# A change to a kernel

A Trainium2 kernel in raw Bass. Each change is traced through the code before it is run; then its result is given, and at the end why.

## The inputs

From the reference program:

~~~python
D_MODEL = 1024
BATCH = 1
SEQ = 256
DEPTH = 1
PLE_DIM = 256
D_POOL = 512
POOL_WINDOWS = (2, 4, 8, 16)
N_POOL_GROUPS = len(POOL_WINDOWS)
POOL_GROUP = D_POOL // N_POOL_GROUPS
D_ATTN = D_MODEL - D_POOL
N_HEADS = 8
HEAD_DIM = D_ATTN // N_HEADS
MOBA_BLOCK = 256
MOBA_TOPK = 3
Q_CHUNK = 32
NUM_BUCKETS = 32
MAX_DISTANCE = 128
D_FF = 2816
CONV_WIDTH = 3
EPS = 1e-6
D_IN = D_POOL + 3 * D_ATTN
DEPTH_2 = 2
N_MEM = 256
N_MIXERS = 3
HEAD_DIM_2 = 64
MIX_HEADS = 12
MIX_WIDTH = MIX_HEADS * HEAD_DIM_2
XA_HEADS = 4
XA_WIDTH = XA_HEADS * HEAD_DIM_2
OUT_IN = MIX_WIDTH + XA_WIDTH
ROPE_THETA = 500000.0
ROT_DIM = HEAD_DIM_2 // 4
LN_EPS = 1e-5
RMS_EPS = 1e-6
DEEPNORM_ALPHA = (2.0 * DEPTH_2) ** 0.25
DEEPNORM_BETA = (8.0 * DEPTH_2) ** -0.25
NSA_KV_HEADS = 4
NSA_GROUP = MIX_HEADS // NSA_KV_HEADS
NSA_KV_WIDTH = NSA_KV_HEADS * HEAD_DIM_2
CMP_LEN = 32
CMP_STRIDE = 16
CMP_HIDDEN = 128
SEL_BLOCK = 64
SEL_TOPK = 16
WINDOW = 512
NSA_QBLOCK = 32
MLA_Q_RANK = 256
def setup_inputs(seed=0):
    out = dict(first_inputs(seed))
    for name, value in second_inputs(seed + 1).items():
        if name != "x":
            out[name + "_2"] = value
    return out
def setup_inputs(seed=0):
    import zlib
    import numpy as np
    out = dict(_drawn_inputs(seed))
    spreads = {}
    factors = {'conv_b': 3.584,
     'nsa_cmp_pe_2': 6.227,
     'mla_q_norm_2': 8.0,
     'mla_kv_norm_2': 8.0,
     'moe_b_grp_2': 6.314,
     'moe_b_exp_2': 8.0}
    for name, (base, spread) in spreads.items():
        noise = np.random.default_rng([zlib.crc32(name.encode()), seed]).standard_normal(out[name].shape)
        drawn = base * np.exp(spread * noise) if base else spread * noise
        out[name] = __import__('jax').numpy.asarray(drawn.astype(out[name].dtype))
    for name, factor in factors.items():
        out[name] = (out[name] * factor).astype(out[name].dtype)
    return out
~~~

## The kernel

This version passes the check below. Parts that the changes do not touch are left out, as marked.

~~~python
from contextlib import ExitStack
import numpy as np
import concourse.bass as bass
from concourse import mybir
F32 = mybir.dt.float32
F32R = mybir.dt.float32r
I32 = mybir.dt.int32
ALU = mybir.AluOpType
ACT = mybir.ActivationFunctionType
AX = mybir.AxisListType
T, D = 256, 1024
KC = 8
# ... lines 13 to 22 left out
def two_pi_parts():
    parts, rest = [], 2.0 * np.pi
    for _ in range(4):
        m, e = np.frexp(rest)
        p = np.ldexp(np.floor(m * 512.0) / 512.0, e)
        parts.append(float(p))
# ... lines 29 to 49 left out
        np.float32(500000.0) ** (-np.arange(0, 16, 2, dtype=np.float32) / np.float32(16)),
        np.float32(10000.0) ** (-np.arange(0, 32, 2, dtype=np.float32) / np.float32(32)),
    ]).astype(np.float32)
    end = np.arange(NCMP) * 16 + 31
    t = np.arange(256)
    cok = (end[None, :] <= t[:, None]).astype(np.float32).reshape(2, 128, NCMP).transpose(1, 0, 2)
    rank = np.array([4.0, 3.0, 2.0, 1.0], np.float32)
    row = np.concatenate([inv, cnt.reshape(-1), rank])
    row = np.broadcast_to(row, (128, row.size))
    return np.ascontiguousarray(np.concatenate(
        [ident, causal, np.ascontiguousarray(cok).reshape(128, 30), row,
         1024.0 * ident - (p < np.arange(128)[None, :]).astype(np.float32), np.ones((128, 128), np.float32),
         np.broadcast_to(-np.arange(CAP, dtype=np.float32), (128, CAP)),
         p - np.broadcast_to(CAP * (np.arange(32) // 4 % 4), (128, 32))], axis=1), np.float32), onehot
C_ID, C_MASK, C_COK, C_INV, C_CNT, C_RANK, C_UP, C_ONE, C_IOTA, C_TOK = 0, 128, 384, 414, 438, 502, 506, 634, 762, 794
C_ALL = C_TOK + 32
BLOCKS = [("g", 0), ("u", 0)]
for _p in range(1, 8):
    BLOCKS += [("g", _p), ("d", _p - 1), ("u", _p)]
BLOCKS.append(("d", 7))
NEAR = 4
NHALF = 22
# ... lines 72 to 82 stand in the diff
        self.fills, self.drains, self.at, self.turn, self.size = [0] * 8, [0] * 8, {}, 0, {}
        self.turn_side = 0
    def plan(self, stage, n, banks, own=True):
        self.size[stage] = n
        for i in range(n):
            b = banks[i % len(banks)]
            self.at[stage, i] = (b, self.fills[b], self.drains[b])
            self.fills[b] += own
            self.drains[b] += 1
    def work(self, stage, n, own=True):
        self.plan(stage, n, [(self.turn + i) % 4 for i in range(4)], own)
        self.turn = (self.turn + n) % 4
    def side(self, stage, n):
        self.plan(stage, n, [4 + (self.turn_side + i) % 4 for i in range(4)])
        self.turn_side = (self.turn_side + n) % 4
    def ap(self, stage, i):
        return self.psum[self.at[stage, i][0]]
    def free(self, stage, i):
        b, _, d = self.at[stage, i]
        return self.evac_sem[b], d
    def full(self, stage, i):
        b, f, _ = self.at[stage, i]
# ... lines 105 to 129 left out
def build(nc, ins, out, const, onehot, scratch):
    ctx = ExitStack()
    with ctx:
        def sb(name, shape, dt=F32):
            return ctx.enter_context(nc.sbuf_tensor(name, shape, dt))
        def sem(name):
            return ctx.enter_context(nc.semaphore(name))
# ... lines 137 to 155 left out
        s_s, s_mx, s_ex, s_nm, s_pv = (sem(f"s_{n}") for n in ("s", "mx", "ex", "nm", "pv"))
# ... lines 157 to 169 left out
        psum = [ctx.enter_context(nc.psum_tensor(f"ps{i}", [128, 512], F32)) for i in range(8)]
        B = Banks(psum, [sem(f"s_full{i}") for i in range(8)], [sem(f"s_evac{i}") for i in range(8)])
        slots = []
        for i in range(5):
            if i == 3:
                with ExitStack() as same:
                    pieces = [[same.enter_context(nc.sbuf_tensor(f"{n}{j}", [128, 1024], F32R))
                               for n in ("phi", "plo")] for j in range(4)]
            slots.append(sb(f"w{i}", [128, 4096]))
        x = sb("x", [128, 2, D])
        sb("line_gap", [128, 48])
        with ExitStack() as same:
            hTr, yTr = (same.enter_context(nc.sbuf_tensor(n, [128, KC, T], F32R)) for n in ("hTr", "yTr"))
        hT = sb("hT", [128, KC, T])
        yT = sb("yT", [128, KC, T])
        with ExitStack() as same:
            z_r = same.enter_context(nc.sbuf_tensor("z_r", [128, KC, T], F32R))
        z = sb("z", [128, 2, D])
        cst = sb("cst", [128, C_ALL])
        colv = sb("colv", [128, 128])
        gain_rows = sb("gain_rows", [128, 2 * D])
        gains = [gain_rows[:, i * D:i * D + D] for i in range(2)]
        with ExitStack() as same:
            h2h, h2l = (same.enter_context(nc.sbuf_tensor(n, [128, NJ, T], F32R)) for n in ("h2h", "h2l"))
# ... lines 194 to 199 stand in the diff
        small = sb("small", [128, 1448])
        spare = sb("spare", [128, 2048])
        with ExitStack() as same:
            one_hots = same.enter_context(nc.sbuf_tensor("one_hots", [128, 2, 4, 2, CAP], F32R))
        mkT = sb("mkT", [128, 2, 2, T])
        with ExitStack() as same:
            hots = same.enter_context(nc.sbuf_tensor("hots", [128, 2, T], F32R))
        mv = sb("mv", [128, 2, 2, T])
        wge = sb("wge", [128, 2, KC, 20])
        bge = sb("bge", [128, 2, 20])
        with ExitStack() as same:
            turn_gate = same.enter_context(nc.sbuf_tensor("turn_gate", [128, 192], F32R))
        w2c = sb("w2c", [128, 2, 64])
        sb("turn_gate_end", [128, 64])
        ident = cst[:, C_ID:C_ID + 128]
        mask = cst[:, C_MASK:C_MASK + 256]
        cok = cst[:, C_COK:C_COK + 30].rearrange("p (t n) -> p t n", t=2)
        inv = cst[:, C_INV:C_INV + 24]
        sm_at, ar_at = [0], [0]
        def sm(n):
            a = small[:, sm_at[0]:sm_at[0] + n]
            sm_at[0] += n
# ... lines 222 to 356 left out
        def unit(name, parts, m=0, n=0):
# ... lines 358 to 360 left out
            units.append(dict(parts=parts, parts_so_far=before + len(parts), pieces=(len(piece), len(piece) + n)))
            for j in range(n):
                piece.append((u, j, m))
# ... lines 364 to 392 left out
        for c in range(2):
            by_cols(f"pg{c}", ins["w_ple_gate"][0], c * 512, 512)
        for c in (1, 2, 0):
            by_cols(f"n{c}", w_n, c * 512, 512)
        unit("cmp", [(lambda a, kv=kv: a[:, kv * 2048:kv * 2048 + 2048].rearrange("p (c h) -> p c h", c=16),
                      ins["nsa_cmp_w1_2"][0, kv].rearrange("(c p) h -> p c h", p=128)) for kv in range(2)])
        by_cols("n4", w_n, 2048, 420)
        by_cols("n3", w_n, 1536, 512)
        unit("n5", [cols(w_n, KC, 2468, 128)], KC * 128, 1)
        by_cols("oa0", w_o2[0], 0, 512)
        by_cols("oa1", w_o2[0], 512, 512)
        by_cols("m0", w_m, 0, 416)
        by_cols("m1", w_m, 416, 256)
        by_cols("ob0", w_o2[1], 0, 512)
        unit("uq", [(lambda a: a[:, 0:2304].rearrange("p (c n) -> p c n", c=2),
                     ins["mla_w_uq_2"][0].rearrange("(c p) n -> p c n", p=128))])
        unit("ukv", [(lambda a: a[:, 0:1536], ins["mla_w_ukv_2"][0])])
        by_cols("ob1", w_o2[1], 512, 512)
        def slot_of(name):
            return slots[name_of[name] % 3]
        def loaded(name):
            u = name_of[name]
# ... lines 415 to 427 stand in the diff
        def used(p, c):
            return s_pc, 2 * p + 1 + c
        def half_number(kind, p, ee, ab):
            return 4 * BLOCKS.index((kind, p)) + 2 * ab + ee
        def expert(p, ee):
            return 4 * (2 * (p % 2) + ee) + p // 2
        def half_source(i, n):
            (kind, p), ab, ee = BLOCKS[n // 4], n // 2 % 2, n % 2
            w = ins[{"g": "moe_w_gate_2", "u": "moe_w_up_2", "d": "moe_w_down_2"}[kind]][i, expert(p, ee)]
            if kind == "d" and p == 7:
                return w[:, ab * 512:(ab + 1) * 512].rearrange("(c p) n -> p c n", p=128)
            if kind == "d":
                return w[ab * 256:(ab + 1) * 256, :].rearrange("(p c) n -> p (c n)", c=2)
            return w[ab * 512:(ab + 1) * 512, :].rearrange("(j p c) n -> p j (c n)", p=128, c=NEAR)
        def projected(t, c, n):
            return pjA[:, t, c * 512:c * 512 + n] if c < 3 else pjB[:, t, c * 512 - PJ_B:c * 512 - PJ_B + n]
        def x_block(t, k):
            hf, q = k // NEAR, k % NEAR
            return x[:, t, 512 * hf + q:512 * hf + 512:NEAR]
        def logit_block(i, k):
            at = (i * KC + k) * 20 - LOGITS_AT[i]
            return wge[:, :, :, :].rearrange("p i k n -> p (i k n)")[:, at:at + 128]
# ... lines 450 to 467 left out
        def home(i, n):
            if n < NHALF:
                return FIRST[i][n]
            often = [h for h in FIRST[i] if h not in ONCE[i]]
# ... lines 472 to 476 left out
        def many_order(i):
            at_h = {n: FIRST[i][n] for n in range(NHALF)}
# ... lines 479 to 481 left out
            loads.append((MOVED, late, NHALF - 1))
            busy = sorted(n for n, h in at_h.items() if h not in ONCE[i])
            for n in range(NHALF - 1, 96):
                old = busy.pop(0)
                at_h[n] = at_h[old]
                loads.append((n, at_h[n], old))
                busy.append(n)
# ... lines 489 to 567 left out
        def pair_jobs(heads, make, p0=0):
            jobs = []
            for p in range(heads // 2):
                for t in range(2):
                    for half in range(2):
                        j = make(2 * p + half, t)
                        j.update(t=t, half=half, pair=p0 + p)
                        jobs.append(j)
# ... lines 576 to 607 left out
        for jobs in attn:
            for j in jobs:
                j.update(J=count, q0=tiles[-1], todo=[(q, s) for q, sp in enumerate(j["S"]) for s in range(sp[2] // 128)])
                tiles.append(tiles[-1] + len(j["S"]))
# ... lines 612 to 620 left out
        def sync_program(e):
# ... lines 622 to 624 left out
            def consumed(name):
                if name in stage_of:
                    return B.full(*stage_of[name])
                return s_cut, units[name_of[name]]["pieces"][1]
# ... lines 629 to 701 left out
                    for n, h in zip(range(TWICE, 96), homes):
                        e.dma_start(halves[i][h].rearrange("p (c n) -> p c n", n=512)[:, :, at],
                                    half_source(i, n)[:, :, at]).then_inc(s_tail if piece else s_wh[h], 16)
            def same_count(i, path):
                for h in range(NHALF):
                    less = max(loads_of[i][h]) - loads_of[i][h][path]
                    if less:
                        e.sem_inc(s_wh[h], 16 * less)
            def expert_loads(i, held, after):
                s = s_m[i]
                for n in FREED[i]:
                    if i == 0 and n == 1:
                        e.wait_ge(*B.full("qt", 2))
                    elif i == 0 and n == 2:
                        e.wait_ge(*consumed(held[0]))
                    elif i == 0 and n == 4:
                        e.wait_ge(*B.full("pt", 5))
                    elif i == 0 and n == 10:
                        e.wait_ge(*consumed(held[1]))
                    elif i == 1 and n in (1, 3):
                        e.wait_ge(*consumed(held[n // 2]))
                    elif i == 1 and n == 5:
# ... lines 724 to 734 stand in the diff
                    elif n == 20:
                        e.wait_ge(*B.full(f"xr{i}1", 1))
                        for t in range(2):
                            e.wait_ge(s_x[t], 4 + 2 * i)
                    elif n == 21:
                        e.wait_ge(*B.full(f"lg{i}1", 0))
                    expert_half(i, FIRST[i].index(n))
                e.wait_ge(s_most, i + 1)
                n = e.value_load(most_i, min_val=0, max_val=T)
                before[i] = nc.cur_bb
                e.br_cond(n <= CAP, f"few{i}_sp", f"many{i}_sp")
                nc.switch_bb(f"few{i}_sp", before[i])
                for n in range(NHALF, TWICE):
                    e.wait_ge(s["wf"], half_done(half_before(i, n)))
                    expert_half(i, n)
                e.wait_ge(s["wf"], max(half_done(half_before(i, n)) for n in range(TWICE, 96)))
                last_halves(i, [home(i, n) for n in range(TWICE, 96)])
                if after:
                    e.wait_ge(s["wf"], last_use(2, 3))
                    load(after[0], False)
                    e.wait_ge(s["wf"], last_use(10, 11))
                    load(after[1], False)
# ... lines 757 to 762 left out
            expert_loads(0, ("n5", "oa0", "oa1"), ("m0", "m1", "ob0"))
# ... lines 764 to 773 left out
            for i in range(2):
                nc.switch_bb(f"many{i}_sp", before[i])
                s, after = s_m[i], (("m0", "m1", "ob0"), ())[i]
                e.wait_ge(s_wh[many_loads[i][NHALF][1]], 16 * (loads_before(i, many_loads[i][NHALF][1]) + 1))
                for n, h, old in many_loads[i][NHALF:]:
# ... lines 779 to 781 left out
                    elif kind == "d":
# ... lines 783 to 795 left out
        def tensor_program(e):
# ... lines 797 to 844 left out
            def memory_beside(i, step):
# ... lines 846 to 848 left out
                pc = cut(first_piece("mv0" if i else "mk0") + j)
# ... lines 850 to 860 left out
            def cut(p):
                e.wait_ge(s_cut, p + 1)
                return [a[:, 0:piece[p][2]] for a in pieces[place_of(p)]]
            def tok3_steps(bks, pair, n, p0, steps, each=2, rows=None, ready=None):
                for j in steps:
                    pc = cut(p0 + j)
# ... lines 867 to 883 left out
            def feat3(stage, i0, pair, n, chunk, p0, turned=None):
                bks = [claim(stage, i0 + c) for c in range(2)]
                for j in range(4):
# ... lines 887 to 889 left out
                    pc = cut(p0 + j)
# ... lines 891 to 912 left out
            def out_proj(stage, pair, p0, rows=None, begun=False):
# ... lines 914 to 918 left out
                for t in range(2):
                    for j in range(4):
                        pc = cut(p0 + 4 + j)
# ... lines 922 to 926 left out
                        elif t == 1:
# ... lines 928 to 935 left out
            def attention(a):
# ... lines 937 to 940 left out
                for u in range(n + 4):
# ... lines 942 to 952 left out
                                ins_ = e.matmul(psum[2 * (u % 2) + j["half"]][:, q * 256:q * 256 + w], lq, kk,
                                                start=True, stop=True)
                        ins_.then_inc(s_s, 2)
                    if a == 0 and u == n:
                        e.wait_ge(s_small, 16 * 7)
                    if a == 0 and n <= u <= n + 1:
                        mixed(a, u - 2, (2 * (u - n), 2 * (u - n) + 1))
                    if u == 4:
                        if a == 1:
                            await_empty("pt")
                        keep_on(psum[7], (0, 4, 3)[a])
                    if a == 1 and u == 1:
                        e.wait_ge(s_pcn, 2)
                        turn_shares(range(4))
                    if a == 1 and u == 2:
                        turn_shares(range(4, 6))
                    if 3 <= u <= n + 2:
                        for i in (2 * u - 6, 2 * u - 5):
                            j = jobs[i]
                            bk = claim(f"t{a}", i)
                            e.wait_ge(s_nm, j["J"] + 1)
                            for o, (q, s) in enumerate(j["todo"]):
# ... lines 975 to 981 stand in the diff
                        memory_beside(0, u)
                    if a == 0 and 5 <= u < 9:
                        memory_beside(1, u - 5)
                    if u >= 4:
                        two = jobs[2 * u - 8:2 * u - 6]
                        t = two[0]["t"]
                        if t == 0:
                            claim(f"o{a}", two[0]["pair"])
                        ob = B.ap(f"o{a}", two[0]["pair"])
                        for i in (2 * u - 8, 2 * u - 7):
                            e.wait_ge(*B.empty(f"t{a}", i))
                        mm = [[(j["v"][q][s], Tr[j["J"] % 4][:, o * 128:o * 128 + 128]) for o, (q, s) in enumerate(j["todo"])]
                              + j.get("extra", []) for j in two]
                        for o in range(len(mm[0])):
                            for j, m in zip(two, mm):
                                hp = j["half"] * 64
                                ins_ = e.matmul(ob[hp:hp + 64, t * 128:t * 128 + 128], *m[o], start=(o == 0),
                                                stop=(o == len(m) - 1))
                        ins_.then_inc(s_pv, 2)
            e.wait_ge(s_id, 16)
            e.wait_ge(s_gain, 16)
            bk = claim("g0", 0)
# ... lines 1004 to 1053 left out
            def down_rows(j, outs):
                pc = cut(p0 + j)
# ... lines 1056 to 1063 left out
            for t in range(2):
                for j in range(NJ - 4, NJ):
# ... lines 1066 to 1068 left out
                    elif t == 1:
# ... lines 1070 to 1156 left out
            bk, pc = claim("xh", 0), cut(first_piece("n5"))
# ... lines 1158 to 1168 left out
            out_proj("oa", (yTr, hTr), first_piece("oa0"), begun=2)
# ... lines 1170 to 1217 left out
            def few_tokens(i, s):
                def gather(m, hf):
# ... lines 1220 to 1222 left out
                    elif hf == 0:
                        e.wait_ge(s["pl"], m)
                    for b in range(2):
# ... lines 1226 to 1228 left out
                        elif m:
# ... lines 1230 to 1315 left out
                for p in range(8):
# ... lines 1317 to 1330 left out
                    elif p:
# ... lines 1332 to 1399 left out
            for j in range(4):
                pc = cut(p0 + j)
# ... lines 1402 to 1457 left out
            out_proj("ob", (yTr, hTr), first_piece("ob0"), begun=3)
# ... lines 1459 to 1468 left out
        def vector_program(e):
# ... lines 1470 to 1486 left out
            def cut(p0, p1):
                for p in range(p0, p1):
                    u, j, m = piece[p]
                    phi, plo = pieces[place_of(p)]
                    e.wait_ge(s_cast, p + 1)
                    e.tensor_tensor(plo[:, 0:m], slots[u % 3][:, j * m:j * m + m], phi[:, 0:m].bitcast(F32),
                                    ALU.subtract).then_inc(s_cut)
# ... lines 1494 to 1554 left out
            def attention(a, out_dst):
                jobs = attn[a]
                n = len(jobs) // 2
                for u in range(n + 5):
# ... lines 1559 to 1574 left out
                    if 3 <= u <= n + 2:
                        i = 2 * u - 5
                        J, w = jobs[i]["J"], 128 * len(jobs[i]["todo"])
                        e.wait_ge(*B.full(f"t{a}", i))
                        if J >= 4:
                            e.wait_ge(s_pv, J - 3)
                        e.tensor_copy(Tr[J % 4][:, 0:w], B.ap(f"t{a}", i)[:, 0:w]).then_inc(B.sem_empty(f"t{a}", i))
                    if 5 <= u and jobs[2 * u - 9]["t"]:
                        p = jobs[2 * u - 9]["pair"]
                        low(f"o{a}", p, hTr[:, out_dst + p, :], B.ap(f"o{a}", p)[:, 0:256], yTr[:, out_dst + p, :])
                    if 1 <= u <= n:
                        two = jobs[2 * u - 2:2 * u]
                        nq = len(two[0]["S"])
                        ms = unit_stats(two[0]["J"] // 2)
                        e.wait_ge(s_ex, tiles[two[1]["J"] + 1])
                        gates = two[0].get("gates")
                        if gates is None:
                            e.reciprocal(ms[:, 2, 0:2 * nq], ms[:, 1, 0:2 * nq]).then_inc(s_rc)
                        else:
                            own.step(e.reciprocal(ms[:, 2, 0:2 * nq], ms[:, 1, 0:2 * nq]))
                            settle()
                            r4 = ms[:, 2, :].rearrange("p (h q) -> p h q", h=2)
                            e.tensor_tensor(r4, r4, gates, ALU.mult).then_inc(s_rc)
# ... lines 1598 to 1603 stand in the diff
                    if a == 0 and n <= u <= n + 1:
                        for g in (2 * (u - n), 2 * (u - n) + 1):
                            low("mix", g, hTr[:, g, :], B.ap("mix", g)[:, 0:256], yTr[:, g, :], colv[:, PSC + g:PSC + g + 1])
            e.wait_ge(s_id, 16)
            for t in range(2):
                e.wait_ge(s_sq, t + 1)
                inverse_root(rstd[:, t:t + 1], sq[:, t:t + 1], 1e-6, 1.0 / D)
                e.tensor_scalar(z[:, t, 0:128], ident, rstd[:, t:t + 1], None, ALU.mult).then_inc(s_z)
                if t == 0:
                    evac("g0", 0, first_gain, B.ap("g0", 0)[:, 0:8])
            e.wait_ge(*B.empty("g0", 0))
            def gained_low(c, t):
                e.wait_ge(s_hi, hi.next())
                for q in range(4):
                    kc, at = 4 * c + q, slice(t * 128, t * 128 + 128)
                    ins_ = e.scalar_tensor_tensor(yTr[:, kc, at], B.ap("h1", 2 * c + t)[:, q * 128:q * 128 + 128],
                                                  first_gain[:, kc:kc + 1], hTr[:, kc, at].bitcast(F32), ALU.mult,
                                                  ALU.subtract)
                ins_.then_inc(B.sem_empty("h1", 2 * c + t))
            cut(0, 1)
            gained_low(0, 0)
            gained_low(0, 1)
            gained_low(1, 0)
            gained_low(1, 1)
            cut(1, 4)
# ... lines 1629 to 1656 left out
            for n, (stage, dst) in enumerate((("u", uT), ("q", qT), ("k", kT))):
                p0 = first_piece(f"in{n}")
                cut(p0 + 4, p0 + 8)
# ... lines 1660 to 1666 left out
                elif stage == "q":
# ... lines 1668 to 1681 left out
            cut(p0 + 4, p0 + 7)
            evac("v", 1, vt[:, 1, :], B.ap("v", 1)[:, :], None, used(p0 + 3, 1))
            cut(p0 + 7, p0 + 8)
# ... lines 1685 to 1688 left out
            cut(p0 + 4, p0 + 8)
# ... lines 1690 to 1697 left out
            cut(p0, p0 + 2)
            evac("mv1", 0, mv[:, 1, 0, :], B.ap("mv1", 0)[:, 0:256])
            turned_low("h2b", 0, 1, (hTr, yTr))
            cut(p0 + 2, p0 + 4)
            for u in range(NJ // 2):
                p0 = first_piece(f"up{u}")
                cut(p0 + 4, p0 + 8)
# ... lines 1705 to 1722 left out
            cut(p0 + 4, p0 + NJ)
# ... lines 1724 to 1730 left out
            cut(p0, p0 + 1)
            turned_low("x2b", 0, 1, (hTr, yTr))
            cut(p0 + 1, p0 + 4)
            cut(p0 + 4, p0 + 8)
# ... lines 1735 to 1757 left out
            for hf in range(2):
                gated(0, hf)
                if hf:
                    cut(p0 + 8, p0 + 9)
# ... lines 1762 to 1764 left out
            cut(p0 + 9, p0 + 12)
# ... lines 1766 to 1773 left out
            cut(p0 + 4, p0 + 8)
# ... lines 1775 to 1780 left out
            cut(p0 + 4, p0 + 8)
            second_row(3, 2, 512, p0 + 3)
            p0 = first_piece("n0")
            cut(p0 + 4, p0 + 6)
# ... lines 1785 to 1789 left out
            cut(p0 + 6, p0 + 8)
            second_row(5, 0, 512, p0 + 3)
            p0 = first_piece("n4")
            cut(p0 + 4, p0 + 5)
            for t in range(2):
                e.wait_ge(*B.empty("n", t))
                e.wait_ge(*B.empty("n", 4 + t))
                rope_heads(t, 0, 12)
                e.wait_ge(s_rope, 3 + t)
            cut(p0 + 5, p0 + 8)
            second_row(7, 4, 420, p0 + 3)
            evac("qt", 1, qT2[:, 2:4, :], B.ap("qt", 1)[:, :].rearrange("p (c t) -> p c t", c=2), -0.125)
            e.wait_ge(*B.empty("cc0", 0))
            tk = [a[0:NCMP, 0:32].rearrange("p (h d) -> p h d", h=4) for a in tmp4]
            rope(kcm[0][0:NCMP, :, 0:8], kcm[0][0:NCMP, :, 8:16], 2, 0, 8, [4], tk, NCMP).then_inc(s_kcr)
            p0 = first_piece("n3")
            cut(p0 + 4, p0 + 5)
            e.wait_ge(*B.full("kt", 0))
            e.wait_ge(s_kcz, 8)
            for q in range(2):
                wt = B.ap("kt", 0)[64 * q:64 * q + 64, 0:75].rearrange("p (h n) -> p h n", h=5)
                for c in range(3):
# ... lines 1812 to 1818 stand in the diff
                e.wait_ge(*B.empty("n", 8 + t))
                rope_heads(t, 1792, 4)
                e.wait_ge(s_rope, 5 + t)
            settle()
            for t in range(2):
                p3 = pc3[t]
                e.wait_ge(*B.full("cs", t))
                e.scalar_tensor_tensor(p3, B.ap("cs", t)[:, 0:180].rearrange("p (h n) -> p h n", h=12), -1.0,
                                       cbias[:, t, :].unsqueeze(1).broadcast_to([128, 12, NCMP]), ALU.mult,
                                       ALU.add).then_inc(B.sem_empty("cs", t))
                e.wait_ge(*B.empty("cs", t))
                if t:
                    e.wait_ge(s_csx, 1)
                own.step(e.tensor_reduce(cms[:, 0, :], p3, AX.X, ALU.max))
                settle()
                e.tensor_tensor(p3, p3, cms[:, 0, :].unsqueeze(2).broadcast_to([128, 12, NCMP]),
                                ALU.subtract).then_inc(s_csx)
            for t in range(2):
                p3 = pc3[t]
                e.wait_ge(s_cse, t + 1)
                if t:
                    e.wait_ge(s_pcn, 1)
# ... lines 1841 to 1854 left out
            def mixed(stage, i, p0, ahead):
                own.step(e.memset(scores, -3.0e38))
                cut(p0 + ahead, p0 + 8)
# ... lines 1858 to 1860 left out
                for t in range(2):
                    add_stats(stage, 2 + t, t, 1, (s_pc, 2 * p0 + (16 if t else 9)))
                    rooted.append(variance(t))
# ... lines 1864 to 1871 left out
            mixed("oa", 0, first_piece("oa0"), 2)
# ... lines 1873 to 1969 left out
            def finish_summed(i, s):
# ... lines 1971 to 1977 left out
                for t in range(2):
                    if i == 0 and t:
                        cut(first_piece("m0"), first_piece("m0") + 1)
# ... lines 1981 to 2094 left out
            for t in range(2):
                turned_low("x4", 2 * t, t, (hTr, yTr))
            cut(p0 + 1, p0 + 4)
            cut(p0 + 4, p0 + 7)
            evac("m", 1, pm[:, 1, 0:416], B.ap("m", 1)[:, 0:416], None, used(p0 + 3, 1))
            cut(p0 + 7, p0 + 8)
            e.wait_ge(s_msq, 4)
            for n, w in enumerate((256, 128)):
                e.tensor_scalar(rsm[:, n, :], sqm[:, n, :], 1.0 / w, 1e-6, ALU.mult, ALU.add).then_inc(s_var)
                root.next()
            e.wait_ge(s_rstd, root.n)
            for t in range(2):
                for n, (c0, w) in enumerate(((0, 256), (256, 128))):
                    e.tensor_scalar(pm[:, t, c0:c0 + w], pm[:, t, c0:c0 + w], rsm[:, n, t:t + 1], None,
                                    ALU.mult).then_inc(s_mnorm)
            tr = [a[:, 0:16] for a in tmp4]
            for t in range(2):
                rope(pm[:, t, 384:400], pm[:, t, 400:416], t, 8, 24, [], tr).then_inc(s_mrope)
                e.wait_ge(s_mrope, t + 1)
            e.wait_ge(*B.full("cq", 0))
            for c in range(2):
                ins_ = e.tensor_scalar(cqT[:, c, :], B.ap("cq", 0)[:, c * 256:c * 256 + 256], colv[:, QN + c:QN + c + 1],
# ... lines 2117 to 2124 stand in the diff
                    return
                qk = qks[0][part % 2]
                if part == 2:
                    e.wait_ge(*B.full("mt0", 1))
                evac(f"mp{n}", 1, qk[:, 1, :, :], B.ap(f"mp{n}", 1)[:, 0:384].rearrange("p (h d) -> p h d", h=4))
                for t in range(2):
                    e.wait_ge(*B.empty(f"mp{n}", t))
                    ins_ = rope(qk[:, t, :, 64:80], qk[:, t, :, 80:96], t, 8, 24, [4], trq)
                    ins_.then_inc(s_qr)
                    e.wait_ge(s_qr, 2 * part + t + 1)
            def turned_heads(n):
                part, kind = n // 2, n % 2
                dst, h0 = (qT3, kT3)[kind], 4 * part + 2
                evac(f"mt{n}", 1, dst[0:96, h0:h0 + 2, :], B.ap(f"mt{n}", 1)[0:96, :].rearrange("p (h t) -> p h t", h=2),
                     None if kind else -float(96.0 ** -0.5))
            for n in range(6):
                project(n)
                if n >= 2:
                    turned_heads(n - 2)
            turned_heads(4)
            turned_heads(5)
            attention(2, 0)
            mixed("ob", 1, first_piece("ob0"), 2)
            experts(1)
            e.br("end_dve")
            for i in range(2):
# ... lines 2151 to 2158 left out
                if i == 0:
                    cut(first_piece("m0"), first_piece("m0") + 1)
                e.br(f"rest{i}_dve")
            nc.switch_bb("end_dve", before[1])
        def scalar_program(e):
# ... lines 2164 to 2183 left out
            def cast(p0, p1):
                for p in range(p0, p1):
                    u, j, m = piece[p]
                    if p == 0:
                        e.wait_ge(s_first, 16)
                    elif j == (0 if u else 1):
                        e.wait_ge(s_w[u % 3], 16 * units[u]["parts_so_far"])
                    old = piece_at(place_of(p), p)
                    if old is not None:
                        e.wait_ge(s_pc, 2 * old + 2)
                    e.copy(pieces[place_of(p)][0][:, 0:m], slots[u % 3][:, j * m:j * m + m]).then_inc(s_cast)
# ... lines 2195 to 2203 left out
            def attention(a, out_dst):
                jobs = attn[a]
                n = len(jobs) // 2
                for u in range(n + 5):
                    if 3 <= u <= n + 2:
                        i = 2 * u - 6
                        J, w = jobs[i]["J"], 128 * len(jobs[i]["todo"])
                        e.wait_ge(*B.full(f"t{a}", i))
                        if J >= 4:
                            e.wait_ge(s_pv, J - 3)
                        e.copy(Tr[J % 4][:, 0:w], B.ap(f"t{a}", i)[:, 0:w]).then_inc(B.sem_empty(f"t{a}", i))
                    if 5 <= u and jobs[2 * u - 9]["t"]:
                        p = jobs[2 * u - 9]["pair"]
                        high(f"o{a}", p, yTr[:, out_dst + p, :], B.ap(f"o{a}", p)[:, 0:256], None,
                             (s_pv, jobs[2 * u - 9]["J"] + 1))
                    if u < n:
                        ms = unit_stats(jobs[2 * u]["J"] // 2)
                        for i in (2 * u, 2 * u + 1):
                            j = jobs[i]
                            J, nq = j["J"], len(j["S"])
                            P = prob(J)
                            if u >= 4:
                                e.wait_ge(*B.full(f"t{a}", i - 8))
                            for q, (lq, kk, w, mk) in enumerate(j["S"]):
                                c, m = slice(q * 256, q * 256 + w), j["half"] * nq + q
                                e.wait_ge(s_mx, j["q0"] + q + 1)
                                src = psum[2 * (u % 2) + j["half"]] if mk is None else P
                                e.activation(P[:, c], src[:, c], ACT.Exp, bias=ms[:, 0, m:m + 1], scale=-1.0,
                                             accum_out=ms[:, 1, m:m + 1]).then_inc(s_ex)
# ... lines 2233 to 2238 stand in the diff
                    if a == 0 and n <= u <= n + 1:
                        for g in (2 * (u - n), 2 * (u - n) + 1):
                            high("mix", g, yTr[:, g, :], B.ap("mix", g)[:, 0:256], colv[:, PSC + g:PSC + g + 1])
                    if a == 0 and u in (4, 9):
                        i = u // 9
                        evac("kv0", i, (mv if i else mkT)[:, 0, :, :], B.ap("kv0", i)[:, :].rearrange("p (c t) -> p c t", c=2),
                             None, used(first_piece("mv0" if i else "mk0") + 1, 1))
            for t in range(2):
                e.wait_ge(s_xin[t], 16)
                row_squares(t)
            cast(0, 1)
            e.wait_ge(*B.empty("g0", 0))
            def gained_high(c, t):
                e.wait_ge(*B.full("h1", 2 * c + t))
                for q in range(4):
                    kc = 4 * c + q
                    ins_ = e.mul(hTr[:, kc, t * 128:t * 128 + 128], B.ap("h1", 2 * c + t)[:, q * 128:q * 128 + 128],
                                 first_gain[:, kc:kc + 1])
                ins_.then_inc(s_hi)
            gained_high(0, 0)
            gained_high(0, 1)
            gained_high(1, 0)
            gained_high(1, 1)
            cast(1, 4)
            for n, (stage, dst) in enumerate((("u", uT), ("q", qT), ("k", kT))):
                p0 = first_piece(f"in{n}")
                cast(p0 + 4, p0 + 8)
# ... lines 2266 to 2280 left out
            cast(p0 + 4, p0 + 7)
            evac("v", 0, vt[:, 0, :], B.ap("v", 0)[:, :], None, used(p0 + 3, 0))
            cast(p0 + 7, p0 + 8)
# ... lines 2284 to 2286 left out
            cast(p0 + 4, p0 + 8)
# ... lines 2288 to 2294 left out
            cast(p0, p0 + 2)
            evac("mk1", 0, mkT[:, 1, :, :], B.ap("mk1", 0)[:, :].rearrange("p (c t) -> p c t", c=2))
            turned_high("h2a", 0, 0, hTr)
            cast(p0 + 2, p0 + 4)
            evac("mv1", 1, mv[:, 1, 1, :], B.ap("mv1", 1)[:, 0:256])
            turned_high("h2b", 0, 1, hTr)
            for u in range(NJ // 2):
                p0 = first_piece(f"up{u}")
                cast(p0 + 4, p0 + 8)
# ... lines 2304 to 2319 left out
            cast(p0 + 4, p0 + NJ)
# ... lines 2321 to 2324 left out
            cast(p0, p0 + 1)
            for o in range(4):
                t, hf = o // 2, o % 2
                if o == 1:
                    cast(p0 + 1, p0 + 2)
# ... lines 2330 to 2332 left out
            cast(p0 + 2, p0 + 4)
            cast(p0 + 4, p0 + 8)
            for i in range(4):
# ... lines 2336 to 2339 left out
                if i == 2:
                    cast(p0 + 8, p0 + 10)
            for t in range(2):
                turned_high("x3", 2 * t, t, hTr)
            cast(p0 + 10, p0 + 12)
# ... lines 2345 to 2356 left out
            for i, c in ((0, 1), (2, 2), (4, 0)):
                p0 = first_piece(f"n{c}")
                cast(p0 + 4, p0 + 8)
# ... lines 2360 to 2362 left out
                for c in range(0, 5, 2):
                    i = 3 * kv + c // 2
                    m, lo = min(2, 5 - c), 1 if c == 0 else 0
                    e.wait_ge(*B.full("kc", i))
                    wt = B.ap("kc", i)[:, 0:m * 256].rearrange("p (c t) -> p c t", c=m)
                    ins_ = e.copy(X[0:64, c + lo - 1:c + m - 1, :], wt[0:64, lo:m, :])
                    if c < 4:
                        ins_ = e.copy(X[64:128, c:c + 2, 0:T - 1], wt[64:128, :, 1:T])
                    ins_.then_inc(B.sem_empty("kc", i))
            p0 = first_piece("n4")
            cast(p0 + 4, p0 + 6)
            keys("ks", ksT)
            cast(p0 + 6, p0 + 7)
            hidden(0)
            cast(p0 + 7, p0 + 8)
            first_row(6, 4, 420, p0 + 3)
            hidden(1)
            for i in (0, 2):
                evac("qt", i, qT2[:, 2 * i:2 * i + 2, :], B.ap("qt", i)[:, :].rearrange("p (c t) -> p c t", c=2), -0.125)
            for kv in range(2):
                evac(f"cc{kv}", 0, kcm[kv][0:NCMP, :, :], B.ap(f"cc{kv}", 0)[0:NCMP, 0:256].rearrange("p (h d) -> p h d", h=4))
            for i in (6, 7):
# ... lines 2385 to 2391 stand in the diff
                e.activation(pc3[t], pc3[t], ACT.Exp).then_inc(s_cse)
            evac("xh", 0, xqT[:, 1, :], B.ap("xh", 0)[:, 0:256], -0.125, used(first_piece("n5"), 1))
            keys("kw", kwT)
            evac("xq", 0, xqT[:, 0, :], B.ap("xq", 0)[:, 0:256], -0.125)
            attention(1, 0)
            p0 = first_piece("oa0")
            cast(p0 + 2, p0 + 8)
            def experts(i):
                s = s_m[i]
                for t in range(2):
                    for c in range(2):
                        evac(f"xr{i}{t}", c, xT[:, 4 * c:4 * c + 4, t * 128:t * 128 + 128],
                             B.ap(f"xr{i}{t}", c)[:, :].rearrange("p (c t) -> p c t", c=4))
                for j in range(2):
                    for t in range(2):
                        half = x[:, t, 512 * j:512 * j + 512]
                        if j == 0:
                            e.wait_ge(s_x[t], 4 + 2 * i)
                            e.wait_ge(s_rstd, 9 + 6 * i + t)
                        e.mul(half, half, rstd[:, t:t + 1]).then_inc(s_xh)
                e.wait_ge(s_most, i + 1)
                n = e.value_load(most_i, min_val=0, max_val=T)
# ... lines 2414 to 2472 left out
                    e.copy(gbcs[ex % 2], psum[0][:, 0:256]).then_inc(s["y0"])
                    for f in range(4):
                        n = 4 * ex + f
                        e.wait_ge(s["uf"], n + 1)
                        if n >= 3:
                            e.wait_ge(s["pl"], n - 2)
                        e.activation(tms[n % 3], psum[1 + n % 3][:, 0:256], ACT.Silu).then_inc(s["ua"])
            experts(0)
            p0 = first_piece("m0")
            cast(p0, p0 + 2)
            for t in range(2):
                turned_high("x4", 2 * t, t, hTr)
            cast(p0 + 2, p0 + 4)
            cast(p0 + 4, p0 + 7)
            evac("m", 0, pm[:, 0, 0:416], B.ap("m", 0)[:, 0:416], None, used(p0 + 3, 0))
            cast(p0 + 7, p0 + 8)
            for sem_, n in B.all_empty("m"):
                e.wait_ge(sem_, n)
            for t in range(2):
                for n, (c0, w) in enumerate(((0, 256), (256, 128))):
                    if t or n:
                        e.wait_ge(s_msq, 2 * t + n)
# ... lines 2495 to 2502 stand in the diff
                if part == 2:
                    e.wait_ge(*B.full(f"mt{n - 4}", 1))
                if kind == 0:
                    evac(f"mp{n}", 0, qk[:, 0, :, :], B.ap(f"mp{n}", 0)[:, 0:384].rearrange("p (h d) -> p h d", h=4))
                    return
                for t in range(2):
                    e.wait_ge(*B.full(f"mp{n}", t))
                    b4 = B.ap(f"mp{n}", t)[:, :].rearrange("p (h d) -> p h d", h=4)
                    e.copy(qk[:, t, :, 0:64], b4[:, :, 0:64])
                    e.copy(vm[:, t, 4 * part:4 * part + 4, :], b4[:, :, 64:128]).then_inc(B.sem_empty(f"mp{n}", t))
            def turned_heads(n):
                part, kind = n // 2, n % 2
                dst, h0 = (qT3, kT3)[kind], 4 * part
                evac(f"mt{n}", 0, dst[0:96, h0:h0 + 2, :], B.ap(f"mt{n}", 0)[0:96, :].rearrange("p (h t) -> p h t", h=2),
                     None if kind else -float(96.0 ** -0.5))
            for n in range(6):
                project(n)
                if n >= 2:
                    turned_heads(n - 2)
            turned_heads(4)
            turned_heads(5)
            attention(2, 0)
            p0 = first_piece("ob0")
            cast(p0 + 2, p0 + 8)
# ... lines 2527 to 2536 left out
        def pool_program(e):
# ... lines 2538 to 2583 left out
            e.wait_ge(s_pv, 16)
# ... lines 2585 to 2627 left out
            def experts(i):
# ... lines 2629 to 2635 left out
                e.wait_ge(s["wf"], max(half_done(FIRST[i].index(h)) for h in ONCE[i]))
# ... lines 2637 to 2682 left out
        block = ctx.enter_context(nc.Block())
# ... lines 2684 to 2722 left out
~~~

## The check

Each version is built for the chip and then run in the instruction-level simulator with its race detector on. The run must end, and the outputs must be finite and agree with the reference within bounds. A version can fail by a data race, a semaphore race, a deadlock, NaN or inf, wrong values, a read of memory that it has not written, or a refusal by the build. The simulator fills memory that was never written with NaN and refuses most reads of bytes that still belong to an earlier tile. The race detector takes semaphore waits and drains, with what follows from them, as order. Queue order serves between TensorE's matmuls and transposes, except in the row-tile case below; on another engine it does not order a compute instruction's write after an earlier compute instruction's read, whatever the distance. It also counts as data races, when nothing orders them, two engines on one PSUM bank and 32-partition quadrant, reads included; two matmuls from different row tiles of one tiling mode into one bank and quadrant; and two Pool instructions in which different Q7 cores both read or both write the same 16 partitions, the cores being counted from each operand's start partition. A wait on an engine's compute instruction covers its earlier compute instructions. Most reads of SBUF or PSUM bytes last written under another tensor's name are refused, padding included.

## Change 1, to the kernel above

~~~diff
--- before.py
+++ after.py
@@ -72,11 +72,11 @@
 ONCE = ((9, 19, 20), (11, 19, 20))
 MOVED = 7
 TWICE = 94
-FIRST = ([0, 1, 2, 3, 4, 16, 17, 19, 5, *range(8, 16), 6, 7, 18, 20, 21],
-         [0, 5, 6, 1, 2, 3, 4, 19, 16, 17, 7, *range(10, 16), 8, 9, 18, 20, 21])
-FREED = ([*range(5), 16, 17, 5, *range(8, 16), 6, 7, *range(18, 22)],
-         [0, 16, 17, *range(1, 8), *range(10, 16), 8, 9, *range(18, 22)])
-PLACES = ((14, 15, 6, 7), (14, 15, 8, 9))
+FIRST = ([0, 1, 2, 3, 4, 14, 15, 19, 16, 17, 5, *range(9, 14), 6, 7, 8, 18, 20, 21],
+         [0, 5, 6, 1, 2, 3, 4, 19, *range(14, 18), 7, 11, 12, 13, 8, 9, 10, 18, 20, 21])
+FREED = ([*range(5), *range(14, 18), 5, *range(9, 14), 6, 7, 8, *range(18, 22)],
+         [0, *range(14, 18), *range(1, 8), 11, 12, 13, 8, 9, 10, *range(18, 22)])
+PLACES = ((6, 7, 8), (8, 9, 10))
 class Banks:
     def __init__(self, psum, full, evac):
         self.psum, self.full_sem, self.evac_sem = psum, full, evac
@@ -194,6 +194,8 @@
         with ExitStack() as same:
             arena_r = same.enter_context(nc.sbuf_tensor("arena_r", [128, 10240], F32R))
         arena = sb("arena", [128, ARENA])
+        with ExitStack() as same:
+            ring_r = same.enter_context(nc.sbuf_tensor("ring_r", [128, 5120], F32R))
         ring = sb("ring", [128, 5120])
         Pb, Tb = ([ring[:, b + i * 512:b + i * 512 + 512] for i in range(3)] for b in (0, 2048))
         Lb = [ring[:, b:b + 512] for b in (1536, 3584)]
@@ -415,13 +417,17 @@
             return s_w[u % 3], 16 * units[u]["parts_so_far"]
         def first_piece(name):
             return units[name_of[name]]["pieces"][0]
+        pieces_of_ring = []
         for a in (6144, 8192):
             pieces.append([arena_r[:, b:b + 1024] for b in (a, a + 1024)])
+        for b in (1024, 2048, 3072, 4096):
+            pieces_of_ring.append(ring_r[:, b:b + 1024])
+        pieces += [pieces_of_ring[0:2], pieces_of_ring[2:4]]
         heads = [first_piece(name) for name in ("oa0", "ob0")]
         def place_of(p):
             for p0 in heads:
                 if p0 <= p < p0 + 8:
-                    return (0, 1, 4, 5)[(p - p0) % 4]
+                    return 4 + (p - p0) % 4
             return p % 4
         def piece_at(at, p):
             return max((q for q in range(p) if place_of(q) == at), default=None)
@@ -724,11 +730,11 @@
                         e.wait_ge(*B.full("mt5", 1))
                     if n == (5, 7)[i]:
                         e.wait_ge(s_pv, (40, 72)[i])
-                    elif n == (8, 10)[i]:
+                    elif n == (9, 11)[i]:
                         e.wait_ge(s_pv, (48, 80)[i])
                     elif n == 12:
                         e.wait_ge(*consumed(held[2]))
-                    elif n in (16, 17):
+                    elif 14 <= n < 18:
                         e.wait_ge(s_pc, 2 * piece_at(n - 14, heads[i]) + 2)
                     elif n in PLACES[i]:
                         e.wait_ge(s_pc, 2 * (heads[i] + 4 + PLACES[i].index(n)) + 2)
@@ -975,7 +981,7 @@
                                 c = q * 256 + s * 128
                                 ins_ = e.transpose(bk[:, o * 128:o * 128 + 128], prob(j["J"])[:, c:c + 128], ident)
                             ins_.then_inc(B.sem_full(f"t{a}", i))
-                    if u == (n + 1 if a else n + 2):
+                    if u == n + 2:
                         e.wait_ge(s_ex, tiles[jobs[-1]["J"] + 1])
                         heads_proj(a, range(1))
                     if a == 0 and u < 4:
@@ -1598,6 +1604,9 @@
                     if a == 1 and u < 3:
                         c = 2 * u + 1
                         evac("pt", c, PcT2[c][0:NCMP, :, :], B.ap("pt", c)[0:NCMP, :].rearrange("p (h t) -> p h t", h=2))
+                    if a and u in (n + 1, n + 2):
+                        p = first_piece(("oa0", "ob0")[a - 1]) + u - n - 1
+                        cut(p, p + 1)
                     if a == 0 and u in (6, 7, 11, 12):
                         p = first_piece("out0") + (6, 7, 11, 12).index(u)
                         cut(p, p + 1)
@@ -1812,7 +1821,6 @@
                     h = (2 * c + q) // 3 + 1 - q
                     ins_ = e.tensor_copy(kcB[64 * q:64 * q + 64, :, c, q, :], wt[:, h:h + 3:2, :])
             ins_.then_inc(B.sem_empty("kt", 0))
-            cut(p0 + 5, p0 + 7)
             second_row(9, 3, 512, p0 + 3)
             e.wait_ge(s_kcr, 1)
             for t in range(2):
@@ -2117,8 +2125,6 @@
                                        None, ALU.mult)
             ins_.then_inc(B.sem_empty("cq", 0))
             evac("ck", 0, ckT[:, 0, :], B.ap("ck", 0)[:, 0:256], colv[:, KN:KN + 1])
-            p0 = first_piece("ob0")
-            cut(p0, p0 + 2)
             def project(n):
                 part, kind = n // 2, n % 2
                 if kind:
@@ -2233,6 +2239,10 @@
                     if a == 1 and u < 3:
                         c = 2 * u
                         evac("pt", c, PcT2[c][0:NCMP, :, :], B.ap("pt", c)[0:NCMP, :].rearrange("p (h t) -> p h t", h=2))
+                    if a and u in (n, n + 1):
+                        p = first_piece(("oa0", "ob0")[a - 1]) + u - n
+                        e.wait_ge(s_pv, (40, 72)[a - 1])
+                        cast(p, p + 1)
                     if a == 0 and u in (5, 6, 10, 11):
                         p = first_piece("out0") + (5, 6, 10, 11).index(u)
                         cast(p, p + 1)
@@ -2385,7 +2395,7 @@
                 e.wait_ge(*B.empty("n", i))
             e.activation(sgt, pjB[:, :, 2304 - PJ_B:2340 - PJ_B], ACT.Sigmoid).then_inc(s_sgt)
             p0 = first_piece("n3")
-            cast(p0 + 4, p0 + 7)
+            cast(p0 + 4, p0 + 5)
             first_row(8, 3, 512, p0 + 3)
             for t in range(2):
                 e.wait_ge(s_csx, t + 1)
@@ -2495,8 +2505,6 @@
                     e.activation(Lb[0][:, 0:w], pm[:, t, c0:c0 + w], ACT.Square, accum_out=sqm[:, n, t:t + 1]).then_inc(s_msq)
             evac("xq2", 0, xqT2, B.ap("xq2", 0)[:, :].rearrange("p (c t) -> p c t", c=2), -0.125,
                  used(first_piece("m1") + 3, 1))
-            p0 = first_piece("ob0")
-            cast(p0, p0 + 2)
             def project(n):
                 part, kind = n // 2, n % 2
                 qk = qks[kind][part % 2]
~~~

### Trace

1. The hunks, in order.
- FIRST, FREED and PLACES: expert-half homes are reordered, and PLACES shrinks to three entries.
- `ring_r`: an F32R alias of `ring`, [128, 5120].
- `pieces`: places 6 and 7 are added on ring columns 1024..5119. `place_of` for head pieces becomes 4..7.
- `expert_loads`: the s_pv 48/80 wait moves from home 8/10 to 9/11. Homes 14 to 17 wait on s_pc.
- TensorE: `heads_proj` runs at u == n + 2 for every attention.
- VectorE: head pieces 0 and 1 are cut at u = n+1 and n+2. Two earlier `cut` calls go.
- ScalarE: the same pieces are cast at u = n and n+1 after a wait on s_pv 40/72. Two earlier casts go.

2. Are the new tables complete? FIRST[0]: 5+2+1+2+1+5+3+3 = 22. FREED[0]: 5+4+1+5+3+4 = 22. FIRST[1]: 8+4+1+3+3+3 = 22. FREED[1]: 1+4+7+3+3+4 = 22. Each names 0..21 once. `MOVED = 7` is a half index; FIRST[i][7] is home 19 before and after, in both lists. The tables stay permutations.

3. Does the alias sit on `ring`? `ring_r` is allocated in an inner ExitStack, as `arena_r` is, that closes before `ring = sb("ring", [128, 5120])`, and with equal size. Place 6 is columns 1024..2047 (phi) and 2048..3071 (plo). Place 7 is 3072..4095 and 4096..5119. The last column is 5119, in bounds, with no new space. `bitcast(F32)` of phi in `cut` is the form the other places use, and each half is written under `ring_r` before it is read.

4. Piece numbering. A 512-column unit has 8 × 512 = 4096 columns, four pieces of 1024. So n3 has 4, n5 has 1, and oa0 starts at first_piece("n3") + 5. `cast(p0 + 4, p0 + 7)` used to cover n5 and oa0 pieces 0 and 1; now it covers n5 only. Attention 1 casts oa0 pieces 0 and 1, then `cast(p0 + 2, p0 + 8)` does the rest. s_cast and s_cut still rise in piece order. For ob0, m0+m1 are eight pieces, ending at `cast(p0 + 7, p0 + 8)`; attention 2 then takes pieces 0 and 1. Counts are contiguous.

5. Can the new waits cycle? Attention 0 leaves s_pv at 16; final values 48 and 80 give 32 jobs and n = 16 for a = 1 and 2. TensorE at trip u ends with s_pv = 16 + 2(u - 3), so 40 comes at u = 15; likewise 48 + 24 = 72. TensorE trip 15 needs T of jobs 22 and 23, copied by ScalarE and VectorE at u = 14. ScalarE waits for 40 at u = 16, so it waits on earlier work. VectorE cuts piece 0 at u = 17 after s_cast. TensorE needs that at u = 18. VectorE trip 17 needs `B.full` of job 29, transposed at TensorE u = 17, and s_pv for job 25, issued at u = 16. None waits on trip 18. No cycle appears. The old u = n + 1 would have demanded the cut earlier; the hunk moves it to match.

6. Is the ring free when piece p0+2 is written? Its phi covers Pb[2] and Lb[0], its plo part of Tb. ScalarE's last trip, u = 20, runs `high(..., (s_pv, jobs[2 * u - 9]["J"] + 1))` for job 31: J = 47, so s_pv 48. That increment comes from the last PV matmul, and a wait on an instruction covers TensorE's earlier ones, transposes of `prob(J)` included. TensorE had waited for the T copies and for s_nm. VectorE's plo waits s_cast, inheriting the order. In attention 2 the same line gives 80. Closed for P and T.

7. Reuse among pieces: p0+6 finds `piece_at(6, p0+6)` = p0+2 and waits `2 * old + 2`; p0+4 finds p0 at place 4. Head pieces no longer stand in places 0 to 3.

8. Homes. A half is 4 × 512 = 2048 columns, so places 0 to 3 are the four halves of w3 and w4, homes 14 to 17. Their wait `2 * piece_at(n - 14, heads[i]) + 2` names the last piece before the head units at that place, and no head piece lands there afterwards. Homes 6 and 7 (8 and 9 for i = 1) match places 4 and 5: the old table paired them with head pieces +6 and +7, whose places were 4 and 5; the new pairs them with +4 and +5, again places 4 and 5. Home 8/10 now waits for +6, the last piece of place 6.

9. Does a home cover place 7, ring 3072..5119? Piece +7 has no PLACES entry, and home 9/11 waits only for s_pv 48/80. If home 9 lay there, its DMA would race with the cast of p0+3. The definition of `halves` is left out. The printed lines show only that 9 is in ONCE and was loaded straight after 8; no overlap is shown, so this stays a risk rather than a finding.

10. Places 4 and 5 are now written after s_pv 40/72 instead of 48/80. Home 5/7 is released at that same value, which marks the twelve own heads done (24 jobs). The last four heads, from memory, must keep nothing in arena 6144..10239; that layout is left out. `mkT` and `mv` are separate tensors, which covers their keys and values.

11. Does delaying the casts starve the loads? Home 10 waits `consumed("oa0")`, all four pieces cut, and pieces 2 and 3 were already cast after the attention before the change. Home 12 waits on oa1 likewise. FREED puts 6, 7 and 8 after these, and Sync issues the loads of the head units before the `expert_loads` call that waits on their pieces, so the Sync queue waits on no piece whose own load is behind it.

12. Scratch: `Lb[0]` takes ScalarE squares in the m stage, after experts(0) and so after oa is used up, and before ob0 pieces enter the ring. Printed `mixed` lines name no ring buffer; where `scores` lies is not printed.

13. Weighing. The counts, the wait chain and the tables agree. The riskiest new access is the cast of p0+2 and p0+3 into the ring, closed for P and T by the s_pv 48/80 wait in `high`. The remaining doubt is home 9/11 against place 7, and arena contents at s_pv 40; either would be a data race. The forecast is a pass.

Verdict before the run: it passes the check (chance of passing: 69 in 100).

### Result

The version failed with a data race.

~~~text
RaceCondition: Single-core race (core 0)
WRITE(hT) without proper synchronization with prior op READ(hTr) which is PE instruction #2910, but this WRITE is only synchronized with PE instructions through #2907. The current op is SDMA packets on HWDGE queue of SP (qSPDynamicHW) engines 0,1,2,3,4,5,6,7,8,9,10,11,12,13,14,15 (#118 on engine 0).
Prior Instruction I-4424 :  PE Matmult out=[dt.float32@ps2_set:[[512, 128], [1, 512]]] in=[dt.float32r@ring_r_set+3072:[[5120, 128], [1, 512]], dt.float32r@hTr_set+1664:[[2048, 128], [1, 128]]] start_tensor_calc=False stop_tensor_calc=False tile_size=(128, 128) tile_position=(0, 0) 
Current Instruction I-225 :  SP DMACopy out=[dt.float32@hT_set:[[2048, 128], [1, 2048]]] in=[dt.float32@in_moe_w_up_2_set+6553600:[[2048, 128], [1, 2048]]] queue=qSPDynamicHW mode=Copy oob_is_err=True cce_op=AluOpType.bypass single_packet=False ant_dge_precooked=True  update:S[s_wh18]+=16
~~~

## Trying a fix

The SP DMA with `s_wh18` writes home 18, in `hT`, while PE matmul #2910 may still read hTr+1664: chunk 6, second token half. Its weights at ring_r+3072 are place 7; with SP past the wait for piece +6, that is head piece +7. The write is ordered only through PE #2907. The old four-entry `PLACES` made home 7 (9 for i = 1) wait for +7, and home 18, which has no wait of its own, followed it in `FREED`. The three-entry `PLACES` ends at +6, so that cover is gone for both i. Step 9 noticed the missing entry but looked only at the ring. A repair can supply `s_pc` for +7 before home 18; waiting there leaves homes 6, 7, 8 early and covers the later homes through SP's order.

~~~diff
--- before.py
+++ after.py
@@ -739,4 +739,6 @@
                     elif n in PLACES[i]:
                         e.wait_ge(s_pc, 2 * (heads[i] + 4 + PLACES[i].index(n)) + 2)
+                    elif n == 18:
+                        e.wait_ge(s_pc, 2 * (heads[i] + 7) + 2)
                     elif n == 20:
                         e.wait_ge(*B.full(f"xr{i}1", 1))
~~~

The wait takes the value the old last `PLACES` entry used, 2 * (heads[i] + 7) + 2, so it is reachable and covers every output-projection matmul that reads `hTr` or `yTr`. Homes 18 to 21 stand behind it in both calls; no load that piece +7 needs does. No space or count changes. The remaining risk is a fault hidden later, above all in attention 2, where arena homes and ring pieces meet code that is left out. A pass is likelier than not. Chance of passing: 77 in 100.

The patched version passed the check.

The run confirms that the wait for piece +7 removes the reported race, and the check found no second fault behind it; the patched version was not run on a chip. It cures the fault. Homes 18 to 21 again start only after piece +7, as before the change, so the patch gives up no part of the change. The branch serves both values of `i`, and the printed lines show no other place to mend.

## Why change 1 failed

Engines are ordered only by semaphores, as the Trainium skill's architecture page states, so a load into a tensor needs a wait that covers the last matmul reading it. Home 18 had borrowed that wait from the load in front of it on SP's queue, through index 3 of `PLACES`. A chip could therefore overwrite operands not yet read; neither version was run on one.

The trace in hindsight. Step 9 came nearest: "Piece +7 has no PLACES entry". It then asked only whether home 9 overlaps place 7 in the ring, and never asked which later load had relied on +7, nor which other operands that piece reads. Step 8 likewise matched homes 6, 7 and 8 to places and stopped.

No step visited home 18. The printed `FREED[0]` ends 6, 7, 8, 18, 19, 20, 21, and the branches give 18 no wait. `halves` is not printed, but the call `out_proj("oa", (yTr, hTr), ...)` shows both tensors passed to the projection, and each has 2048 columns, exactly one home.

Step 13 summed up wrongly. Its claim that the tables agree missed the wait that home 18 had lost, and its "remaining doubt" left home 18 out, so its forecast of a pass was false. Its doubts about home 9/11 and about the arena at s_pv 40 were not what the message reported. The patched version leaves those lines alone and passes the check.

To carry over. When a change shortens a list of waits on an in-order issuing queue, follow each dropped wait to every later load whose own waits do not cover the same work, and check all operands of the work it covered, not only the buffer it was named for.
